# A change to a kernel

A Trainium2 kernel in raw Bass. Each change is traced through the code before it is run; then its result is given, and at the end why.

## The inputs

From the reference program:

~~~python
D_MODEL = 1024
BATCH = 1
SEQ = 512
DEPTH = 2
CHUNK = 64
EPS = 1e-6
D_RNN = 1536
RNN_BLOCKS = 16
BLOCK_W = D_RNN // RNN_BLOCKS
CONV_WIDTH = 4
LRU_C = 8.0
HEAD_DIM = 64
N_Q_HEADS = D_MODEL // HEAD_DIM
N_KV_HEADS = 2
GROUP = N_Q_HEADS // N_KV_HEADS
WINDOW = 128
WINDOW_CHUNKS = WINDOW // CHUNK
KEYS_PER_BLOCK = WINDOW_CHUNKS * CHUNK
NEG_INF = -1e30
D_FF = ((8 * D_MODEL // 3 + 255) // 256) * 256
kernel_name = "yoco_rglru_swa_sink_alibi_sandwich"
_drawn_inputs = setup_inputs
def setup_inputs(seed: int = 0) -> dict:
    key = jax.random.key(seed)
    ks = jax.random.split(key, 24)
    n_a = DEPTH // 2
    n_b = DEPTH - n_a
    f32 = jnp.float32
    nrm = lambda k, shape, fan: jax.random.normal(k, shape, f32) * fan ** -0.5
    gain = lambda k, shape: 1.0 + 0.05 * jax.random.normal(k, shape, f32)
    a0 = jax.random.uniform(ks[9], (n_a, D_RNN), f32, 0.9, 0.999)
    sig = a0 ** (1.0 / LRU_C)
    return {
        "x": jax.random.normal(ks[0], (BATCH, SEQ, D_MODEL), f32),
        "a_w_in": nrm(ks[1], (n_a, D_MODEL, 2 * D_RNN), D_MODEL),
        "a_conv_w": nrm(ks[2], (n_a, CONV_WIDTH, D_RNN), CONV_WIDTH),
        "a_conv_b": 0.01 * jax.random.normal(ks[3], (n_a, D_RNN), f32),
        "a_w_rg": nrm(ks[4], (n_a, RNN_BLOCKS, BLOCK_W, BLOCK_W), BLOCK_W),
        "a_b_rg": 0.01 * jax.random.normal(ks[5], (n_a, RNN_BLOCKS, BLOCK_W), f32),
        "a_w_ig": nrm(ks[6], (n_a, RNN_BLOCKS, BLOCK_W, BLOCK_W), BLOCK_W),
        "a_b_ig": 0.01 * jax.random.normal(ks[7], (n_a, RNN_BLOCKS, BLOCK_W), f32),
        "a_lam": jnp.log(sig / (1.0 - sig)),
        "a_w_out": nrm(ks[8], (n_a, D_RNN, D_MODEL), D_RNN),
        "kv_norm": gain(ks[10], (D_MODEL,)),
        "w_kv": nrm(ks[11], (D_MODEL, 2 * N_KV_HEADS * HEAD_DIM), D_MODEL),
        "b_w_q": nrm(ks[12], (n_b, D_MODEL, N_Q_HEADS * HEAD_DIM), D_MODEL),
        "b_sinks": jax.random.normal(ks[13], (n_b, N_Q_HEADS), f32),
        "b_w_o": nrm(ks[14], (n_b, N_Q_HEADS * HEAD_DIM, D_MODEL), N_Q_HEADS * HEAD_DIM),
        "ffn_w_gu": nrm(ks[15], (DEPTH, D_MODEL, 2 * D_FF), D_MODEL),
        "ffn_w_down": nrm(ks[16], (DEPTH, D_FF, D_MODEL), D_FF),
        "mix_pre": gain(ks[17], (DEPTH, D_MODEL)),
        "mix_post": gain(ks[18], (DEPTH, D_MODEL)),
        "ffn_pre": gain(ks[19], (DEPTH, D_MODEL)),
        "ffn_post": gain(ks[20], (DEPTH, D_MODEL)),
    }
def setup_inputs(seed=0):
    import zlib
    import numpy as np
    out = dict(_drawn_inputs(seed))
    spreads = {}
    factors = {'a_b_rg': 23.658, 'a_b_ig': 8.0}
    for name, (base, spread) in spreads.items():
        noise = np.random.default_rng([zlib.crc32(name.encode()), seed]).standard_normal(out[name].shape)
        drawn = base * np.exp(spread * noise) if base else spread * noise
        out[name] = __import__('jax').numpy.asarray(drawn.astype(out[name].dtype))
    for name, factor in factors.items():
        out[name] = (out[name] * factor).astype(out[name].dtype)
    return out
~~~

## The kernel

This version passes the check below. Parts that the changes do not touch are left out, as marked.

~~~python
import concourse.bass as bass
from concourse import mybir
from contextlib import ExitStack
F32 = mybir.dt.float32
F32R = mybir.dt.float32r
BF16 = mybir.dt.bfloat16
I32 = mybir.dt.int32
ALU = mybir.AluOpType
ACT = mybir.ActivationFunctionType
AX = mybir.AxisListType
P = 128
D, S, R, FF = 1024, 512, 1536, 2816
DC, RC, FC = D // P, R // P, FF // P
TC = S // P
BW = 96
HD, HEADS, CHUNK = 64, 16, 64
EPS = 1e-6
MASKED = 1e33
W_COLS = 1024
# ... lines 20 to 23 left out
T_KV = T_DN[0] + FC
T_K, T_V = T_KV, T_KV + 2
T_Q = T_KV + 2
Q_TILE = [T_KV + 1, T_KV + 3] + [T_Q + m for m in range(2, DC)]
T_O = T_Q + DC
# ... lines 29 to 31 left out
LAST_K = 4
RI_AT = [0, 256, 640 - 128]
# ... lines 34 to 36 left out
R_CONV_W, R_CONV_B, R_BRG, R_BIG, R_LAM, R_KV, R_Q, R_ROWS = 0, 48, 60, 72, 84, 96, 104, 112
START_PARTS = [(0, 0, 4), (0, 4, 8), (1, 0, 4), (1, 4, 8), (2, 0, 8), (3, 0, 8)]
PAIRS_H = HEADS // 2
# ... lines 40 to 50 left out
def raw_count(t):
    n = 0
    while t >= 0:
        n += 16 * dmas_of(t)
        t = raw_before(t)
    return n
# ... lines 57 to 65 left out
def trunk(nc, x, a_w_in, a_conv_w, a_conv_b, a_w_rg, a_b_rg, a_w_ig, a_b_ig, a_lam, a_w_out,
# ... lines 67 to 81 left out
    raw = sb("raw", [P, 4, W_COLS])
    w_hi = sb("w_hi", [P, 4, W_COLS], F32R)
    w_lo = sb("w_lo", [P, 4, W_COLS], F32R)
# ... lines 85 to 96 left out
    rnn = sb("rnn", [P, R_ROWS])
# ... lines 98 to 107 left out
    y_hi = sb("y_hi", [P, RC, S], F32R)
    y_lo = sb("y_lo", [P, RC, S], F32R)
# ... lines 110 to 113 left out
    t_i = sb("t_i", [P, 3, S])
# ... lines 115 to 117 left out
    gate = sb("gate", [P, 4, S], F32, at["work"])
# ... lines 119 to 135 left out
    v_diag = sb("v_diag", [P, 2 * TC, 2, CHUNK])
    v_hi = sb("v_hi", [P, 2 * TC, P], F32R)
# ... lines 138 to 157 left out
    with ExitStack() as ctx:
        ps = ctx.enter_context(nc.psum_tensor("ps", [P, 8, S], F32))
# ... lines 160 to 165 left out
        def turned_v(half):
            return bank(half).rearrange("p (c n) -> p c n", n=P)
        def sem(name):
            return ctx.enter_context(nc.semaphore(name))
# ... lines 170 to 174 left out
        raw_landed = [sem(f"raw_landed{s}") for s in range(4)]
# ... lines 176 to 187 left out
        raw_scaled = sem("raw_scaled")
        w_hi_ready = sem("w_hi_ready")
        w_lo_ready = sem("w_lo_ready")
        tiles_done = sem("tiles_done")
# ... lines 192 to 216 left out
        gelu_ready = sem("gelu_ready")
        state_ready = sem("state_ready")
        y_ready = sem("y_ready")
        yhi_ready = sem("yhi_ready")
        ylo_ready = sem("ylo_ready")
# ... lines 222 to 229 left out
        vdiag_ready = sem("vdiag_ready")
        khi_ready = sem("khi_ready")
        v_turned = sem("v_turned")
        vhi_ready = sem("vhi_ready")
# ... lines 234 to 256 left out
        def _(sp):
            def raw_free(t):
                if raw_before(t) >= 0:
                    sp.wait_ge(w_lo_ready, raw_before(t) + 1)
            def chunks(t, src):
                raw_free(t)
                dst = raw[:, t % 4, :].rearrange("p (k n) -> p k n", n=P)
                sp.dma_start(dst, src).then_inc(raw_landed[t % 4], 16)
            def rows(t, src):
                raw_free(t)
                sp.dma_start(raw[:, t % 4, :], src).then_inc(raw_landed[t % 4], 16)
# ... lines 268 to 271 left out
            def load_gates(t):
# ... lines 273 to 275 left out
                else:
                    sp.wait_ge(w_lo_ready, t - 8 + 1)
                for b, r0, n, k, p0 in ri_parts:
                    lo = RI_AT[k] + BW * b
                    sp.dma_start(ri_raw[p0:p0 + n, which, lo:lo + BW], rg_v[which][r0:r0 + n, b, g, :])\
                        .then_inc(ri_landed[which], 16)
            def load_gains(b):
                if b == 0:
                    sp.wait_ge(w_lo_ready, T_OUT)
                else:
                    sp.wait_ge(h_ready, TC * b)
                sp.dma_start(gpost[:, :], gain_post[b].broadcast_to([P, D])).then_inc(post_landed, 16)
                if b == 0 or b == 2:
                    if b == 2:
                        sp.wait_ge(hn_ready, TC)
                    sp.dma_start(gpre[:, :], gain_pre[b].broadcast_to([P, D])).then_inc(pre_landed, 16)
# ... lines 292 to 307 left out
            sp.dma_start(sinks_in[:, :], b_sinks[0:1, :].broadcast_to([P, HEADS])).then_inc(params_landed, 16)
# ... lines 309 to 317 left out
            def load_ffn(f):
# ... lines 319 to 322 left out
                for k in range(FC):
                    rows(T_DN[f] + k, dn_v[f][k])
            load_ffn(0)
            def load_queries(m):
                t = Q_TILE[m]
                raw_free(t)
                for g in range(2):
                    dst = raw[:, t % 4, :].rearrange("p (k n) -> p k n", n=P)[:, :, HD * g:HD * g + HD]
                    sp.dma_start(dst, q_v[:, :, g, m, :]).then_inc(raw_landed[t % 4], 16)
            chunks(T_K, kv_v[:, :, 0, :])
            load_queries(0)
            chunks(T_V, kv_v[:, :, 1, :])
            for m in range(1, DC):
                load_queries(m)
            for m in range(DC):
                t = T_O + m
                raw_free(t)
                for g in range(2):
                    sp.dma_start(raw[HD * g:HD * g + HD, t % 4, :], o_v[g, m, :, :]).then_inc(raw_landed[t % 4], 16)
# ... lines 342 to 347 left out
            for half in range(2):
                sp.wait_ge(h_ready, 4 * TC + half)
                cols = slice(half * S, half * S + S)
                sp.dma_start(out[0, S - P:S, cols], h[:, TC - 1, cols]).then_inc(out_stored, 16)
            sp.wait_ge(out_stored, 16 * (TC + 1))
        @block.gpsimd
        def _(pool):
# ... lines 355 to 361 left out
                                    pattern=[[-1, P]], channel_multiplier=1).then_inc(ident_ready, 1)
            nc.gpsimd.memset(ri_raw[:, :, :], 0.0).then_inc(zero_ready, 1)
            for n in range(HEADS):
                nc.gpsimd.memset(slopes[:, n:n + 1], -(2.0 ** (-8.0 * (n + 1) / HEADS)))
            nc.gpsimd.iota(dist_i[:, :], pattern=[[-1, WIN]], base=CHUNK, channel_multiplier=1)\
                .then_inc(consts_ready, 1)
# ... lines 368 to 407 stand in the diff
                if t >= T_END:
                    return
                if is_gate_tile(t):
                    which = t % 8 - R_TILE
                    act.wait_ge(ri_landed[which], 96 * (t // 8 + 1))
                elif T_KV <= t < T_O:
                    act.wait_ge(raw_scaled, scaled_index(t) + 1)
                else:
                    act.wait_ge(raw_landed[t % 4], raw_count(t))
                if t >= 4:
                    act.wait_ge(tiles_done, t - 3)
                if is_gate_tile(t):
                    nc.scalar.copy(w_hi[:, t % 4, 0:RI_COLS], ri_raw[:, t % 8 - R_TILE, :]).then_inc(w_hi_ready, 1)
                else:
                    nc.scalar.copy(w_hi[:, t % 4, :], raw[:, t % 4, :]).then_inc(w_hi_ready, 1)
# ... lines 423 to 427 left out
            def x_high(b, t):
                act.wait_ge(turned, TC * b + t + 1)
                nc.scalar.copy(x_hi[:, :, t * P:(t + 1) * P], turned_in(t)).then_inc(xhi_ready, 1)
# ... lines 431 to 437 left out
            def first_high(i):
                t, k0, k1 = START_PARTS[i]
                act.wait_ge(first_turned, i + 1)
                nc.scalar.copy(x_hi[:, k0:k1, t * P:(t + 1) * P], turned_in(t)[:, k0:k1, :]).then_inc(first_hi, 1)
            square_x(0)
            square_x(1)
            split_hi(0)
# ... lines 445 to 447 left out
            split_hi(1)
            square_x(3)
            first_high(4)
            split_hi(2)
# ... lines 452 to 454 left out
            def tanh_i(g):
                for j in range(3):
                    c = 3 * g + j
                    act.wait_ge(tiles_done, 8 * g + I_TILE + 1)
                    if g > 0:
                        act.wait_ge(ylo_ready, c - 2)
                    nc.scalar.activation(t_i[:, j, :], bank((12 * g + 9 + j) % 8), ACT.Tanh,
                                         bias=half_b[:, RC + c:RC + c + 1], scale=0.5).then_inc(ti_ready, 1)
            def tanh_r(g):
                for j in range(3):
# ... lines 465 to 467 left out
                    act.wait_ge(tiles_done, 8 * g + R_TILE + 1)
                    if g > 0:
                        act.wait_ge(state_ready, c - 2)
# ... lines 471 to 483 left out
            def xc_high(g, j):
                act.wait_ge(conv_ready, 3 * g + j + 1)
                nc.scalar.copy(xc_hi[:, j, :], xc[:, j, :]).then_inc(xchi_ready, 1)
            def gelu(g, j):
                c = 3 * g + j
                act.wait_ge(tiles_done, 8 * g + 3 + j + 1)
                if c >= 4:
                    act.wait_ge(y_ready, c - 3)
                nc.scalar.activation(gate[:, c % 4, :], bank((12 * g + 3 + j) % 8), ACT.Gelu_apprx_tanh)\
                    .then_inc(gelu_ready, 1)
            def y_high(g, j):
                c = 3 * g + j
                act.wait_ge(y_ready, c + 1)
                nc.scalar.copy(y_hi[:, c, :], t_i[:, j, :]).then_inc(yhi_ready, 1)
# ... lines 498 to 538 left out
            def boundary(b):
                n = last_tile[b]
                split_hi(n)
# ... lines 542 to 547 left out
                split_hi(n + 1)
                x_high(b, 1)
                split_hi(n + 2)
                pre(b, 2)
                split_hi(n + 3)
# ... lines 553 to 555 left out
                split_hi(n + 4)
                x_high(b, 3)
            boundary(0)
            def ffn(f):
                def silu(n):
                    act.wait_ge(tiles_done, T_GU[f] + 2 * n + 1)
                    nc.scalar.activation(hid_f[:, n, 1, :], bank(2 * n % 8), ACT.Silu).then_inc(silu_ready, 1)
                def hid_high(n):
                    act.wait_ge(hid_ready, FC * f + n + 1)
                    nc.scalar.copy(hid[:, n, 0, :], hid_f[:, n, 1, :]).then_inc(hidhi_ready, 1)
                for p in range(1, 2 * FC):
                    split_hi(T_GU[f] + p + 3)
# ... lines 568 to 571 left out
                for k in range(FC - LAST_K):
                    split_hi(T_DN[f] + k + 3)
# ... lines 574 to 577 left out
            act.wait_ge(tiles_done, T_KV + 1)
            act.wait_ge(kpad_ready, 1)
            nc.scalar.mul(k_hi[:, CHUNK:], bank(0), HD ** -0.5).then_inc(khi_ready, 1)
            split_hi(T_Q + 2)
            def q_high(m):
                act.wait_ge(tiles_done, Q_TILE[m] + 1)
                if m >= 2:
# ... lines 585 to 596 stand in the diff
                for j in js:
                    for g in range(2):
                        n = 2 * j + g
                        nc.scalar.activation(s_sb[:, m % 2, j, :, g, :], s_sb[:, m % 2, j, :, g, :], ACT.Exp,
                                             bias=sm[:, m % 2, 1, n:n + 1], accum_out=sm[:, m % 2, 3, n:n + 1])
                if js[-1] == TC - 1:
# ... lines 603 to 609 left out
            def p_high(m, odd):
                act.wait_ge(pt_ready, 2 * m + odd + 1)
                n = 4 * P - odd * CHUNK
                nc.scalar.copy(p_hi[:, odd, :, :].rearrange("p c n -> p (c n)")[:, 0:n], ps[:, odd, 0:n])\
                    .then_inc(phi_ready, 1)
            def o_high(m):
                act.wait_ge(o_ready, m + 1)
                nc.scalar.copy(o_hi[:, m, :], bank(3)).then_inc(ohi_ready, 1)
            for m in range(-1, PAIRS_H):
# ... lines 619 to 622 left out
                if m >= 0 and T_Q + m + 5 < T_O + 4:
                    split_hi(T_Q + m + 5)
                if m >= 0:
                    p_high(m, 0)
                    p_high(m, 1)
                if m + 1 < PAIRS_H:
                    exponentials(m + 1, [0, 1])
                if 0 <= m < PAIRS_H - 2:
# ... lines 631 to 636 stand in the diff
            boundary(2)
            ffn(1)
            split_hi(T_END - 1)
            for t in range(TC - 1):
                post(3, t)
            for half in range(2):
                act.wait_ge(last_acc, half + 1)
                nc.scalar.activation(junk[:, 0:S], bank(2 * TC - 2 + half), ACT.Square, scale=D ** -0.5,
# ... lines 645 to 653 left out
        def _(dve):
# ... lines 655 to 658 left out
            def split_lo(t):
                if t >= T_END:
                    return
                dve.wait_ge(w_hi_ready, t + 1)
                if t == 1:
                    dve.wait_ge(w_lo_ready, 1)
                if is_gate_tile(t):
                    v.tensor_tensor(w_lo[:, t % 4, 0:RI_COLS], ri_raw[:, t % 8 - R_TILE, :],
                                    w_hi[:, t % 4, 0:RI_COLS].bitcast(F32), ALU.subtract).then_inc(w_lo_ready, 1)
                else:
                    v.tensor_tensor(w_lo[:, t % 4, :], raw[:, t % 4, :], w_hi[:, t % 4, :].bitcast(F32), ALU.subtract)\
                        .then_inc(w_lo_ready, 1)
# ... lines 671 to 674 left out
            def x_low(b, t):
                dve.wait_ge(xhi_ready, TC * b + t + 1)
                cols = slice(t * P, (t + 1) * P)
                v.tensor_tensor(x_lo[:, :, cols], turned_in(t), x_hi[:, :, cols].bitcast(F32), ALU.subtract)\
                    .then_inc(xlo_ready, 1)
            def normalise_x(i):
# ... lines 681 to 688 left out
                v.scalar_tensor_tensor(out=work[:, t % 2, cols], in0=h[:, t, cols], scalar=r, in1=acc(3)[:, cols],
                                       op0=ALU.mult, op1=ALU.mult).then_inc(first_hn, 1)
            def first_low(i):
                t, k0, k1 = START_PARTS[i]
                dve.wait_ge(first_hi, i + 1)
                tok = slice(t * P, (t + 1) * P)
                v.tensor_tensor(x_lo[:, k0:k1, tok], turned_in(t)[:, k0:k1, :], x_hi[:, k0:k1, tok].bitcast(F32),
                                ALU.subtract).then_inc(first_lo, 1)
# ... lines 697 to 707 left out
            v.tensor_copy(rnn[:, :], ps[:, 3, 0:R_ROWS]).then_inc(rnn_ready, 1)
            dve.wait_ge(rnn_ready, 1)
            lam = rnn[:, R_LAM:R_LAM + RC]
            v.tensor_scalar(sp_t[:, 3, :], lam, -1.0, 0.0, ALU.mult, ALU.max)
            then(v.tensor_scalar(sp_t[:, 2, :], lam, -1.0, None, ALU.mult))
            v.tensor_tensor(sp_t[:, 0, :], sp_t[:, 2, :], lam, ALU.max).then_inc(lam_abs, 1)
            split_lo(3)
            def parameters():
                v.tensor_scalar(half_b[:, :], rnn[:, R_BRG:R_BRG + 2 * RC], 0.5, None, ALU.mult)
# ... lines 717 to 719 left out
                then(v.tensor_tensor(sp_t[:, 1, :], sp_t[:, 1, :], sp_t[:, 0, :], ALU.mult))
                then(v.tensor_tensor(sp_t[:, 2, :], sp_t[:, 1, :], sp_t[:, 1, :], ALU.mult))
                then(v.tensor_scalar(sp_t[:, 0, :], sp_t[:, 2, :], 1.0 / 15, 1.0 / 13, ALU.mult, ALU.add))
                for n in (11, 9, 7, 5, 3, 1):
                    then(v.tensor_tensor(sp_t[:, 0, :], sp_t[:, 0, :], sp_t[:, 2, :], ALU.mult))
                    then(v.tensor_scalar(sp_t[:, 0, :], sp_t[:, 0, :], 1.0 / n, None, ALU.add))
                then(v.tensor_tensor(sp_t[:, 0, :], sp_t[:, 0, :], sp_t[:, 1, :], ALU.mult))
                then(v.tensor_scalar(sp_t[:, 0, :], sp_t[:, 0, :], 2.0, None, ALU.mult))
                then(v.tensor_tensor(sp_t[:, 0, :], sp_t[:, 0, :], sp_t[:, 3, :], ALU.add))
                v.tensor_scalar(sp2[:, :], sp_t[:, 0, :], 2.0, None, ALU.mult)
                v.tensor_scalar(sp4[:, :], sp_t[:, 0, :], -4.0, None, ALU.mult)
# ... lines 731 to 735 left out
                then(v.tensor_scalar(dist_n[:, :], dist[:, 1, :], -1.0, None, ALU.mult))
                then(v.tensor_tensor(dist[:, 1, :], dist[:, 1, :], dist_n[:, :], ALU.max))
                v.memset(dist[0:CHUNK, 1, 2 * CHUNK:], MASKED)
                then(v.memset(dist[CHUNK:P, 1, 0:CHUNK], MASKED))
                v.tensor_copy(dist[:, 0, :], dist[:, 1, :])
                then(v.tensor_copy(dist[:, 2, :], dist[:, 1, :]))
                v.memset(dist[:, 0, 0:CHUNK], MASKED).then_inc(params_ready, 1)
            def with_gate(g):
                for j in range(3):
                    dve.wait_ge(ti_ready, 3 * g + j + 1)
                    v.scalar_tensor_tensor(out=t_i[:, j, :], in0=t_i[:, j, :], scalar=1.0, in1=xc[:, j, :],
                                           op0=ALU.add, op1=ALU.mult).then_inc(gated_xc, 1)
            def recurrence(g, j):
                c = 3 * g + j
                dve.wait_ge(roots_ready, c + 1)
                v.scalar_tensor_tensor(out=t_u[:, j, :], in0=e_u[:, j, :], scalar=1.0, in1=t_u[:, j, :],
                                       op0=ALU.add, op1=ALU.mult)
                then(v.scalar_tensor_tensor(out=root[j], in0=e_u[:, j, :], scalar=1.0, in1=root[j],
                                            op0=ALU.add, op1=ALU.mult))
                v.tensor_scalar(t_u[:, j, :], t_u[:, j, :], -1.0, 1.0, ALU.mult, ALU.add)
# ... lines 756 to 761 stand in the diff
                dve.wait_ge(tiles_done, 8 * g + j + 1)
                if g > 0:
                    dve.wait_ge(gated_xc, c - 2)
                tap = R_CONV_W + RC * 3 + c
                then(v.tensor_scalar(xc[:, j, :], src, rnn[:, tap:tap + 1], rnn[:, R_CONV_B + c:R_CONV_B + c + 1],
                                     ALU.mult, ALU.add))
                for back in (1, 2, 3):
                    tap = R_CONV_W + RC * (3 - back) + c
                    ins = v.scalar_tensor_tensor(out=xc[:, j, back:], in0=src[:, 0:S - back], scalar=rnn[:, tap:tap + 1],
                                                 in1=xc[:, j, back:], op0=ALU.mult, op1=ALU.add)
# ... lines 772 to 775 left out
            def xc_low(g, j):
                dve.wait_ge(xchi_ready, 3 * g + j + 1)
                v.tensor_tensor(xc_lo[:, j, :], xc[:, j, :], xc_hi[:, j, :].bitcast(F32), ALU.subtract)\
                    .then_inc(xclo_ready, 1)
            for g in range(5):
                t = 8 * g
                if g > 0:
                    split_lo(t + 3)
                split_lo(t + 4)
# ... lines 785 to 790 left out
                split_lo(t + 5)
                if g < 4:
                    conv(g, 1)
                    xc_low(g, 0)
                split_lo(t + 6)
                if g < 4:
                    conv(g, 2)
# ... lines 798 to 812 stand in the diff
                if t == 0:
                    dve.wait_ge(post_landed, 16 * (b + 1))
                then(v.scalar_tensor_tensor(out=work[:, 0, :], in0=acc(t), scalar=r, in1=gpost[:, :], op0=ALU.mult,
                                            op1=ALU.mult))
                v.tensor_tensor(h[:, t, :], h[:, t, :], work[:, 0, :], ALU.add).then_inc(h_ready, 1)
            def after_pre(b, t):
# ... lines 819 to 821 left out
                if b == 1:
                    v.tensor_scalar(work[:, 1, :], h[:, t, :], r, None, ALU.mult).then_inc(hn_ready, 1)
# ... lines 824 to 826 left out
                v.scalar_tensor_tensor(out=work[:, 1, :], in0=h[:, t, :], scalar=r, in1=gpre[:, :], op0=ALU.mult,
                                       op1=ALU.mult).then_inc(hn_ready, 1)
            def boundary(b):
                n = last_tile[b]
                split_lo(n)
# ... lines 832 to 838 left out
                split_lo(n + 1)
                after_pre(b, 2)
                split_lo(n + 2)
                after_post(b, 3)
                x_low(b, 2)
                split_lo(n + 3)
                after_pre(b, 3)
                split_lo(n + 4)
                x_low(b, 3)
            boundary(0)
            def ffn(f):
                def gated(n):
                    dve.wait_ge(tiles_done, T_GU[f] + 2 * n + 2)
                    dve.wait_ge(silu_ready, FC * f + n + 1)
                    v.tensor_tensor(hid_f[:, n, 1, :], hid_f[:, n, 1, :], bank(2 * n % 8 + 1), ALU.mult)\
                        .then_inc(hid_ready, 1)
                def hid_low(n):
                    dve.wait_ge(hidhi_ready, FC * f + n + 1)
                    v.tensor_tensor(hid[:, n, 1, :], hid_f[:, n, 1, :], hid[:, n, 0, :].bitcast(F32), ALU.subtract)\
                        .then_inc(hidlo_ready, 1)
                for p in range(1, 2 * FC):
                    split_lo(T_GU[f] + p + 3)
# ... lines 861 to 863 left out
                        hid_low(p // 2 - 1)
                for k in range(FC - LAST_K):
                    split_lo(T_DN[f] + k + 3)
                    if k == 0:
                        gated(FC - 1)
                    if k == 1:
# ... lines 870 to 875 stand in the diff
            def q_low(m):
# ... lines 877 to 888 stand in the diff
                for g in range(2):
                    head = m + PAIRS_H * g
                    src = ps[:, 4 + 2 * pair + g, 0:2 * WIN].rearrange("p (c w) -> p c w", w=CHUNK)
                    into = s_sb[:, m % 2, js, :, :, :].rearrange("p j c g w -> p (j c) g w")[:, :, g, :]
                    away = dist[:, pair:pair + 2, :].rearrange("p j (c w) -> p (j c) w", w=CHUNK)
                    ins = v.scalar_tensor_tensor(out=into, in0=away, scalar=slopes[:, head:head + 1], in1=src,
                                                 op0=ALU.mult, op1=ALU.add)
                ins.then_inc(s_read, 1)
            def row_max(m):
# ... lines 898 to 903 left out
                v.tensor_scalar(sm[:, b, 1, :], sm[:, b, 0, :], -1.0, None, ALU.mult)
                v.tensor_tensor(sm[:, b, 2, :], sink, sm[:, b, 0, :], ALU.subtract).then_inc(max_ready, 1)
            def divided(m):
# ... lines 907 to 911 left out
                for j in range(TC):
                    ins = v.tensor_scalar(s_sb[:, b, j, :, 0, :], s_sb[:, b, j, :, 0, :], sm[:, b, 5, 2 * j:2 * j + 1], None,
                                          ALU.mult)
                ins.then_inc(p0_ready, 1)
            def p_low(m, odd):
                dve.wait_ge(phi_ready, 2 * m + odd + 1)
                n = 4 * P - odd * CHUNK
                v.tensor_tensor(p_lo[:, odd, :, :].rearrange("p c n -> p (c n)")[:, 0:n], ps[:, odd, 0:n],
                                p_hi[:, odd, :, :].rearrange("p c n -> p (c n)")[:, 0:n].bitcast(F32), ALU.subtract)\
                    .then_inc(plo_ready, 1)
            def o_low(m):
                dve.wait_ge(ohi_ready, m + 1)
                v.tensor_tensor(o_lo[:, m, :], bank(3), o_hi[:, m, :].bitcast(F32), ALU.subtract).then_inc(olo_ready, 1)
# ... lines 925 to 935 stand in the diff
                    o_low(m - 1)
                if m + 1 < PAIRS_H:
                    biased(m + 1, 0)
# ... lines 939 to 952 stand in the diff
            ffn(1)
            split_lo(T_END - 1)
            for t in range(TC - 1):
                after_post(3, t)
            for half in range(2):
                dve.wait_ge(last_sq, half + 1)
                cols = slice(half * S, half * S + S)
                v.tensor_tensor(work[:, 1, cols], bank(2 * TC - 2 + half), gpost[:, cols], ALU.mult)\
# ... lines 961 to 963 left out
            for half in range(2):
                cols = slice(half * S, half * S + S)
                v.scalar_tensor_tensor(out=h[:, TC - 1, cols], in0=work[:, 1, cols], scalar=r, in1=h[:, TC - 1, cols],
                                       op0=ALU.mult, op1=ALU.add).then_inc(h_ready, 1)
        @block.tensor
        def _(pe):
# ... lines 970 to 973 left out
            def tile_ready(t):
                pe.wait_ge(w_lo_ready, t + 1)
            def columns(t, b, ks=range(DC), tok=slice(0, S)):
                for k in ks:
                    cols = slice(k * P, k * P + P)
                    ins = products(ps[:, b, tok], w_hi[:, t % 4, cols], w_lo[:, t % 4, cols], x_hi[:, k, tok],
                                   x_lo[:, k, tok], k == 0, k == DC - 1)
                return ins
            def rows(t, tok, hi, lo, first, final, halves=(0, 1)):
                for half in halves:
                    n = slice(half * S, half * S + S)
                    nc.tensor.matmul(bank(2 * tok + half), hi, w_hi[:, t % 4, n], start=first, stop=False)
                    nc.tensor.matmul(bank(2 * tok + half), hi, w_lo[:, t % 4, n], start=False, stop=False)
                for half in halves:
                    n = slice(half * S, half * S + S)
                    ins = nc.tensor.matmul(bank(2 * tok + half), lo, w_hi[:, t % 4, n], start=False, stop=final)
                return ins
            def turn(b, t, src):
                pe.wait_ge(hn_ready, TC * b + t + 1)
                for k in range(DC):
                    ins = nc.tensor.transpose(turned_in(t)[:, k, :], src[:, k * P:(k + 1) * P], ident[:, :])
                ins.then_inc(turned, 1)
            def token_half(b, i, first_tile, half):
                t = first_tile + i
                if half == 0:
                    tile_ready(t)
                pe.wait_ge(xlo_ready, TC * b + 2 * half + 2)
# ... lines 1001 to 1008 stand in the diff
                        if k == 0:
                            bank_free(t)
                        tok = slice(t * P, (t + 1) * P)
                        ins = rows(first_tile + k, t, hi(k)[:, tok], lo(k)[:, tok], k == 0, False)
                    ins.then_inc(tiles_done, 1)
            def drain(b, t, ks, first_tile, n_tiles, hi, lo, k_ready):
                tok = slice(t * P, (t + 1) * P)
                for k in ks:
                    if t == 0:
                        tile_ready(first_tile + k)
                        k_ready(k)
                    ins = rows(first_tile + k, t, hi(k)[:, tok], lo(k)[:, tok], False, k == n_tiles - 1)
                    if t == TC - 1:
                        ins.then_inc(tiles_done, 1)
                    if k == n_tiles - 1:
                        if t == TC - 1:
                            pe.wait_ge(tiles_done, first_tile + n_tiles)
# ... lines 1026 to 1028 left out
            def boundary(b, first_tile, n_tiles, hi, lo, k_ready):
                k0 = n_tiles - LAST_K
                args = (first_tile, n_tiles, hi, lo, k_ready)
                drain(b, 0, range(k0, n_tiles), *args)
                drain(b, 1, range(k0, n_tiles), *args)
                if b == 3:
                    drain(b, 2, range(k0, n_tiles), *args)
                    for half in range(2):
                        tok = slice(S - P, S)
                        for k in range(k0, n_tiles):
                            ins = rows(first_tile + k, TC - 1, hi(k)[:, tok], lo(k)[:, tok], False, k == n_tiles - 1,
# ... lines 1040 to 1044 left out
                drain(b, 2, range(k0 + 2, n_tiles), *args)
                drain(b, 3, range(k0, k0 + 2), *args)
                turn(b, 1, work[:, 1, :])
                drain(b, 3, range(k0 + 2, n_tiles), *args)
                t = first_tile + n_tiles
                token_half(b, 0, t, 0)
                turn(b, 2, work[:, 1, :])
                token_half(b, 1, t, 0)
                token_half(b, 2, t, 0)
                turn(b, 3, work[:, 1, :])
# ... lines 1055 to 1061 stand in the diff
                ins = nc.tensor.matmul(bank(6 + half), ones_row[:, :], gain_row[:, half * S:half * S + S], start=True,
                                       stop=True)
            ins.then_inc(gain_spread, 1)
            def first_turn(i):
                t, k0, k1 = START_PARTS[i]
                pe.wait_ge(first_hn, i + 1)
                for k in range(k0, k1):
                    ins = nc.tensor.transpose(turned_in(t)[:, k, :], work[:, t % 2, k * P:(k + 1) * P], ident[:, :])
                ins.then_inc(first_turned, 1)
            def first_half(i):
                tile_ready(i)
                for part in range(2):
                    pe.wait_ge(first_lo, 3 + part)
                    columns(i, i, range(4 * part, 4 * part + 4), slice(0, S // 2))
# ... lines 1076 to 1083 left out
            nc.tensor.transpose(ps[:, 3, 0:R_ROWS], r_rows[0:R_ROWS, :], ident[0:R_ROWS, 0:R_ROWS]).then_inc(rows_ready, 1)
            pe.wait_ge(first_lo, 6)
            for i in range(3):
                columns(i, i, tok=slice(S // 2, S)).then_inc(tiles_done, 1)
            def gate_bank_free(n, g):
# ... lines 1089 to 1095 left out
                sem_of = [conv_ready, gelu_ready, tr_ready, ti_ready][j // 3]
                pe.wait_ge(sem_of, 3 * before + j % 3 + 1)
            def block_gates(g, which):
                t = 8 * g + R_TILE + which
                tile_ready(t)
                if which == 0:
                    pe.wait_ge(xclo_ready, 3 * g + 3)
                for m in range(3):
# ... lines 1104 to 1106 left out
                    for k in ks:
                        cols = slice(RI_AT[k] + P * m, RI_AT[k] + P * m + P)
                        ins = products(bank(n % 8), w_hi[:, t % 4, cols], w_lo[:, t % 4, cols],
                                       xc_hi[:, k, :], xc_lo[:, k, :], k == ks[0], k == ks[-1])
                ins.then_inc(tiles_done, 1)
            for g in range(4):
                for p in range(6):
                    if g == 0 and p < 3:
                        continue
                    tile_ready(8 * g + p)
                    gate_bank_free(12 * g + p, g)
                    columns(8 * g + p, (12 * g + p) % 8).then_inc(tiles_done, 1)
                block_gates(g, 0)
                block_gates(g, 1)
            def out_bank_free(t):
                if t == 0:
                    pe.wait_ge(gelu_ready, RC)
                elif t == 1:
                    pe.wait_ge(tr_ready, RC)
                else:
                    pe.wait_ge(ti_ready, RC - 2 if t == 2 else RC)
# ... lines 1128 to 1134 stand in the diff
                for n in range(2, FC):
                    if n >= 4:
                        pe.wait_ge(hid_ready, FC * f + n - 3)
                    for u in range(2):
                        t = T_GU[f] + 2 * n + u
                        tile_ready(t)
                        columns(t, 2 * n % 8 + u).then_inc(tiles_done, 1)
# ... lines 1142 to 1147 left out
                down(2 * f + 1, *args, [2, 3, 0, 1], gu_bank_free, hid_ready_for)
                boundary(2 * f + 1, *args, hid_ready_for)
            ffn(0)
            def turn_v():
                pe.wait_ge(vdiag_ready, 1)
                for half in range(2):
                    for c in range(4):
                        src = v_diag[:, 4 * half + c, :, :].rearrange("p g n -> p (g n)")
                        ins = nc.tensor.transpose(turned_v(half)[:, c, :], src, ident[:, :])
                    ins.then_inc(v_turned, 1)
            def scores(m):
# ... lines 1159 to 1163 left out
                for pair in range(2):
                    for j in (2 * pair, 2 * pair + 1):
                        qs, keys = slice(j * P, (j + 1) * P), slice(j * P, j * P + WIN)
                        for n, (a, k) in enumerate(((q_hi, k_hi), (q_hi, k_lo), (q_lo, k_hi))):
                            for g in range(2):
                                head = slice(HD * g, HD * g + HD)
                                into = ps[:, 4 + 2 * pair + g, (j % 2) * WIN:(j % 2) * WIN + WIN]
                                ins = nc.tensor.matmul(into, a[head, m % 2, qs], k[head, keys], start=n == 0, stop=n == 2)
                    ins.then_inc(s_ready, 1)
            def queries(m, ks):
                if ks[0] == 0:
                    tile_ready(Q_TILE[m])
                    if m > 2:
                        pe.wait_ge(qlo_ready, m)
                ins = columns(Q_TILE[m], Q_BANK[m], ks)
                if ks[-1] == DC - 1:
                    ins.then_inc(tiles_done, 1)
            def turn_p(m):
# ... lines 1182 to 1188 left out
                def turn_part(c, rows, j, part):
                    n = rows.stop - rows.start
                    col = (c // 2) * P + (CHUNK if n == CHUNK and rows.start == 0 else 0)
                    src = s_sb[rows, b, j, part, :, :].rearrange("p g w -> p (g w)")
                    return nc.tensor.transpose(ps[:, c % 2, col:col + n], src, ident[rows, rows])
                for j in range(TC):
                    ins = turn_part(2 * j + 1, slice(CHUNK, P), j, 2)
                ins.then_inc(pt_half, 1)
                for j in range(TC):
                    ins = turn_part(2 * j, slice(0, P), j, 1)
                ins.then_inc(pt_ready, 1)
                pe.wait_ge(pt_half, m + 1)
                for j in range(1, TC):
                    ins = turn_part(2 * j - 1, slice(0, CHUNK), j, 0)
                ins.then_inc(pt_ready, 1)
            def values(m):
                if m > 0:
                    pe.wait_ge(olo_ready, m)
                for odd in range(2):
                    pe.wait_ge(plo_ready, 2 * m + odd + 1)
                    for i in range(TC):
                        c = 2 * i + odd
                        n = min(P, S - c * CHUNK)
                        into = ps[:, 3, c * CHUNK:c * CHUNK + n]
                        nc.tensor.matmul(into, v_hi[:, c, :], p_hi[:, odd, i, 0:n], start=c == 0, stop=False,
                                         skip_group_check=True)
                        nc.tensor.matmul(into, v_hi[:, c, :], p_lo[:, odd, i, 0:n], start=False, stop=False,
                                         skip_group_check=True)
                        ins = nc.tensor.matmul(into, v_lo[:, c, :], p_hi[:, odd, i, 0:n], start=False, stop=bool(odd),
                                               skip_group_check=True)
                ins.then_inc(o_ready, 1)
            def o_rows(k, t, halves=(0, 1)):
# ... lines 1221 to 1226 stand in the diff
            scores(1)
            turn_p(0)
            queries(2, range(5, DC))
            values(0)
            for m in range(1, PAIRS_H - 2):
                scores(m + 1)
                queries(m + 2, range(0, 5))
                turn_p(m)
                queries(m + 2, range(5, DC))
                values(m)
            m = PAIRS_H - 2
            scores(m + 1)
            turn_p(m)
            pe.wait_ge(s_read, 2 * PAIRS_H)
            pe.wait_ge(olo_ready, 4)
            for k in range(DC - LAST_K):
                tile_ready(T_O + k)
                o_rows(k, 2)
            values(m)
            for k in range(DC - LAST_K):
                o_rows(k, 3)
            turn_p(m + 1)
            pe.wait_ge(qlo_ready, PAIRS_H)
            for k in range(DC - LAST_K):
# ... lines 1251 to 1254 left out
            o_args = (T_O, DC, lambda k: o_hi[:, k, :], lambda k: o_lo[:, k, :])
            for k in range(DC - LAST_K):
                o_rows(k, 0)
                if k == 0:
                    o_ready_for(DC - 1)
                o_rows(k, 1, (1,)).then_inc(tiles_done, 1)
# ... lines 1261 to 1278 left out
~~~

## The check

Each version is built for the chip and then run in the instruction-level simulator with its race detector on. The run must end, and the outputs must be finite and agree with the reference within bounds. A version can fail by a data race, a semaphore race, a deadlock, NaN or inf, wrong values, a read of memory that it has not written, or a refusal by the build. The simulator fills memory that was never written with NaN and refuses most reads of bytes that still belong to an earlier tile. The race detector takes semaphore waits and drains, with what follows from them, as order. Queue order serves between TensorE's matmuls and transposes, except in the row-tile case below; on another engine it does not order a compute instruction's write after an earlier compute instruction's read, whatever the distance. It also counts as data races, when nothing orders them, two engines on one PSUM bank and 32-partition quadrant, reads included; two matmuls from different row tiles of one tiling mode into one bank and quadrant; and two Pool instructions in which different Q7 cores both read or both write the same 16 partitions, the cores being counted from each operand's start partition. A wait on an engine's compute instruction covers its earlier compute instructions. Most reads of SBUF or PSUM bytes last written under another tensor's name are refused, padding included.

## Change 1, to the kernel above

~~~diff
--- before.py
+++ after.py
@@ -368,40 +368,18 @@
             pool.wait_ge(w_hi_ready, 1)
             nc.gpsimd.tensor_tensor(w_lo[:, 0, :], raw[:, 0, :], w_hi[:, 0, :].bitcast(F32), ALU.subtract)\
                 .then_inc(w_lo_ready, 1)
-            for c in range(RC):
-                j = c % 3
-                pool.wait_ge(gelu_ready, c + 1)
-                pool.wait_ge(state_ready, c + 1)
-                nc.gpsimd.tensor_tensor(t_i[:, j, :], t_i[:, j, :], gate[:, c % 4, :], ALU.mult).then_inc(y_ready, 1)
-                pool.wait_ge(yhi_ready, c + 1)
-                nc.gpsimd.tensor_tensor(y_lo[:, c, :], t_i[:, j, :], y_hi[:, c, :].bitcast(F32), ALU.subtract)\
-                    .then_inc(ylo_ready, 1)
             def scale_rows(t):
                 pool.wait_ge(raw_landed[t % 4], raw_count(t))
                 col = R_KV if t in (T_K, T_V) else R_Q
                 tile = raw[:, t % 4, :].rearrange("p (k n) -> p k n", n=P)
                 gains = rnn[:, col:col + DC].rearrange("p (k o) -> p k o", o=1).broadcast_to([P, DC, P])
                 nc.gpsimd.tensor_tensor(tile, tile, gains, ALU.mult).then_inc(raw_scaled, 1)
-            def split_lo(t):
-                pool.wait_ge(w_hi_ready, t + 1)
-                nc.gpsimd.tensor_tensor(w_lo[:, t % 4, :], raw[:, t % 4, :], w_hi[:, t % 4, :].bitcast(F32),
-                                        ALU.subtract).then_inc(w_lo_ready, 1)
             for t in range(T_KV, T_Q + 2):
                 scale_rows(t)
             pool.wait_ge(acc_ready, 2 * TC)
             nc.gpsimd.memset(v_diag[:, :, :, :], 0.0)
             nc.gpsimd.memset(k_hi[:, 0:CHUNK].bitcast(F32), 0.0)
             nc.gpsimd.memset(k_lo[:, 0:CHUNK].bitcast(F32), 0.0).then_inc(kpad_ready, 1)
-            scale_rows(T_Q + 2)
-            scale_rows(T_Q + 3)
-            pool.wait_ge(w_lo_ready, T_Q + 2)
-            split_lo(T_Q + 2)
-            split_lo(T_Q + 3)
-            scale_rows(T_Q + 4)
-            for t in range(T_Q + 4, T_O + 4):
-                split_lo(t)
-                if t + 1 < T_O:
-                    scale_rows(t + 1)
         @block.scalar
         def _(act):
             def split_hi(t):
@@ -585,12 +563,11 @@
                     act.wait_ge(s_ready, 2 * (m - 2) + 2)
                 nc.scalar.copy(q_hi[:, m % 2, :], bank(Q_BANK[m])).then_inc(qhi_ready, 1)
             q_high(0)
-            split_hi(T_Q + 3)
-            split_hi(T_Q + 4)
             q_high(1)
-            for half in range(2):
-                act.wait_ge(v_turned, half + 1)
-                nc.scalar.copy(v_hi[:, 4 * half:4 * half + 4, :], turned_v(half)).then_inc(vhi_ready, 1)
+            def v_high():
+                for half in range(2):
+                    act.wait_ge(v_turned, half + 1)
+                    nc.scalar.copy(v_hi[:, 4 * half:4 * half + 4, :], turned_v(half)).then_inc(vhi_ready, 1)
             def exponentials(m, js):
                 if js[0] == 0:
                     act.wait_ge(max_ready, m + 1)
@@ -631,6 +608,10 @@
                     q_high(m + 2)
                 if m + 1 < PAIRS_H:
                     exponentials(m + 1, [2, 3])
+                if m == -1:
+                    v_high()
+                    split_hi(T_Q + 3)
+                    split_hi(T_Q + 4)
             o_high(PAIRS_H - 1)
             for t in range(T_O + 4, T_O + DC - 1):
                 split_hi(t)
@@ -756,6 +737,16 @@
                 then(v.tensor_tensor(root[j], root[j], t_i[:, j, :], ALU.mult))
                 v.tensor_tensor_scan(t_i[:, j, :], t_u[:, j, :], root[j], 0.0, ALU.mult, ALU.add)\
                     .then_inc(state_ready, 1)
+            def gated_state(g, j):
+                c = 3 * g + j
+                dve.wait_ge(gelu_ready, c + 1)
+                dve.wait_ge(state_ready, c + 1)
+                v.tensor_tensor(t_i[:, j, :], t_i[:, j, :], gate[:, c % 4, :], ALU.mult).then_inc(y_ready, 1)
+            def y_low(g, j):
+                c = 3 * g + j
+                dve.wait_ge(yhi_ready, c + 1)
+                v.tensor_tensor(y_lo[:, c, :], t_i[:, j, :], y_hi[:, c, :].bitcast(F32), ALU.subtract)\
+                    .then_inc(ylo_ready, 1)
             def conv(g, j):
                 c = 3 * g + j
                 src = bank((12 * g + j) % 8)
@@ -798,15 +789,22 @@
                     xc_low(g, 1)
                 if g > 0:
                     recurrence(g - 1, 0)
+                    gated_state(g - 1, 0)
                 split_lo(t + 7)
                 if g < 4:
                     xc_low(g, 2)
                 if g > 0:
+                    y_low(g - 1, 0)
                     recurrence(g - 1, 1)
+                    gated_state(g - 1, 1)
                 split_lo(t + 8)
                 if g > 0:
+                    y_low(g - 1, 1)
                     recurrence(g - 1, 2)
+                    gated_state(g - 1, 2)
                 split_lo(t + 9)
+                if g > 0:
+                    y_low(g - 1, 2)
                 split_lo(t + 10)
             def after_post(b, t):
                 r = reciprocal(post_at(b, t))
@@ -870,6 +868,13 @@
                         hid_low(FC - 1)
             ffn(0)
             boundary(1)
+            def scale_rows(t):
+                dve.wait_ge(raw_landed[t % 4], raw_count(t))
+                tile = raw[:, t % 4, :].rearrange("p (k n) -> p k n", n=P)
+                gains = rnn[:, R_Q:R_Q + DC].rearrange("p (k o) -> p k o", o=1).broadcast_to([P, DC, P])
+                v.tensor_tensor(tile, tile, gains, ALU.mult).then_inc(raw_scaled, 1)
+            dve.wait_ge(raw_scaled, 4)
+            scale_rows(T_Q + 2)
             dve.wait_ge(khi_ready, 1)
             v.scalar_tensor_tensor(out=k_lo[:, CHUNK:], in0=bank(0), scalar=HD ** -0.5, in1=k_hi[:, CHUNK:].bitcast(F32),
                                    op0=ALU.mult, op1=ALU.subtract).then_inc(klo_ready, 1)
@@ -877,12 +882,8 @@
                 dve.wait_ge(qhi_ready, m + 1)
                 v.tensor_tensor(q_lo[:, m % 2, :], bank(Q_BANK[m]), q_hi[:, m % 2, :].bitcast(F32), ALU.subtract)\
                     .then_inc(qlo_ready, 1)
+            scale_rows(T_Q + 3)
             q_low(0)
-            dve.wait_ge(tiles_done, T_V + 1)
-            for g in range(2):
-                head = slice(HD * g, HD * g + HD)
-                ins = v.tensor_copy(v_diag[head, :, g, :], ps[head, 2, :].rearrange("p (c n) -> p c n", n=CHUNK))
-            ins.then_inc(vdiag_ready, 1)
             def biased(m, pair):
                 dve.wait_ge(s_ready, 2 * m + pair + 1)
                 js = slice(2 * pair, 2 * pair + 2)
@@ -925,11 +926,21 @@
             biased(0, 0)
             biased(0, 1)
             row_max(0)
+            dve.wait_ge(tiles_done, T_V + 1)
+            for g in range(2):
+                head = slice(HD * g, HD * g + HD)
+                ins = v.tensor_copy(v_diag[head, :, g, :], ps[head, 2, :].rearrange("p (c n) -> p c n", n=CHUNK))
+            ins.then_inc(vdiag_ready, 1)
+            split_lo(T_Q + 2)
             q_low(1)
             for half in range(2):
                 dve.wait_ge(vhi_ready, half + 1)
                 v.tensor_tensor(v_lo[:, 4 * half:4 * half + 4, :], turned_v(half),
                                 v_hi[:, 4 * half:4 * half + 4, :].bitcast(F32), ALU.subtract).then_inc(v_ready, 1)
+            split_lo(T_Q + 3)
+            scale_rows(T_Q + 4)
+            scale_rows(T_Q + 5)
+            split_lo(T_Q + 4)
             for m in range(PAIRS_H):
                 divided(m)
                 if m >= 1:
@@ -939,14 +950,18 @@
                     biased(m + 1, 1)
                     if m + 2 < PAIRS_H:
                         row_max(m + 1)
+                if m + 2 == PAIRS_H:
+                    split_lo(T_O + 3)
                 p_low(m, 0)
                 p_low(m, 1)
                 if m + 2 == PAIRS_H:
                     row_max(m + 1)
                 if m + 2 < PAIRS_H:
                     q_low(m + 2)
+                    split_lo(T_Q + 5 + m)
+                if T_Q + 6 + m < T_O:
+                    scale_rows(T_Q + 6 + m)
             o_low(PAIRS_H - 1)
-            dve.wait_ge(w_lo_ready, T_O + 4)
             for t in range(T_O + 4, T_O + DC - 1):
                 split_lo(t)
             boundary(2)
@@ -1001,8 +1016,18 @@
                 ins = columns(t, i, tok=slice(half * S // 2, (half + 1) * S // 2))
                 if half == 1:
                     ins.then_inc(tiles_done, 1)
-            def down(b, first_tile, n_tiles, hi, lo, order, bank_free, k_ready):
-                for k in range(n_tiles - LAST_K):
+            def down(b, first_tile, n_tiles, hi, lo, order, bank_free, k_ready, ahead=0):
+                for t in (order if ahead else []):
+                    bank_free(t)
+                    for k in range(ahead):
+                        if t == order[0]:
+                            tile_ready(first_tile + k)
+                            k_ready(k)
+                        tok = slice(t * P, (t + 1) * P)
+                        ins = rows(first_tile + k, t, hi(k)[:, tok], lo(k)[:, tok], k == 0, False)
+                        if t == order[-1]:
+                            ins.then_inc(tiles_done, 1)
+                for k in range(ahead, n_tiles - LAST_K):
                     tile_ready(first_tile + k)
                     k_ready(k)
                     for t in order:
@@ -1055,7 +1080,10 @@
                 token_half(b, 3, t, 0)
                 token_half(b, 0, t, 1)
                 token_half(b, 1, t, 1)
-                token_half(b, 2, t, 1)
+                if b == 1:
+                    columns(t + 2, 2, range(5), slice(S // 2, S))
+                else:
+                    token_half(b, 2, t, 1)
             pe.wait_ge(ident_ready, 1)
             pe.wait_ge(gain_landed, 16)
             for half in range(2):
@@ -1128,7 +1156,7 @@
             def y_ready_for(k):
                 pe.wait_ge(ylo_ready, k + 1)
             out_args = (T_OUT, RC, lambda k: y_hi[:, k, :], lambda k: y_lo[:, k, :])
-            down(0, *out_args, [0, 1, 2, 3], out_bank_free, y_ready_for)
+            down(0, *out_args, [0, 1, 2, 3], out_bank_free, y_ready_for, 3)
             boundary(0, *out_args, y_ready_for)
             def ffn(f):
                 token_half(2 * f, 3, T_GU[f], 1)
@@ -1221,6 +1249,7 @@
                 tok = slice(t * P, (t + 1) * P)
                 return rows(T_O + k, t, o_hi[:, k, tok], o_lo[:, k, tok], k == 0, False, halves)
             scores(0)
+            columns(T_V, 2, range(5, DC), slice(S // 2, S)).then_inc(tiles_done, 1)
             token_half(1, 3, T_KV, 1)
             turn_v()
             queries(2, range(0, 5))
~~~

### Trace

1. Hunks in order.
- Pool loses the product and `y_lo` loop over `RC`, its `split_lo`, and `scale_rows` from `T_Q + 2` on.
- ACT: `q_high(1)` comes earlier; `v_high()` and `split_hi(T_Q + 3)`, `(T_Q + 4)` move to the end of the trip `m == -1`.
- DVE gains `gated_state` and `y_low` (`t_i`, `gate`, `y_hi`, `y_lo`, `y_ready`, `ylo_ready`) between recurrences.
- DVE gains `scale_rows` (`raw`, `raw_scaled`) and `split_lo(T_Q+2..T_O+3)`; the `v_diag` copy moves after `row_max(0)`; the wait for `w_lo_ready` `T_O + 4` goes.
- PE: `down` gets `ahead`, 3 for `T_OUT`. Tile `T_V`, second half, bank 2, is cut into k 0..4 in `boundary(1)` and k 5..7 after `scores(0)`.

2. Who splits each tile once? With B = `T_KV`, `T_Q` = B+2 and `T_O` = B+10. DVE's `boundary(1)` ends at `split_lo(n + 4)`; `ffn(0)` reaches `T_DN`+20, so n = B-1 and the last is B+3 = `T_Q`+1. Then come `T_Q`+2, +3, +4. In the loop, `T_Q + 5 + m` for m 0..5 gives `T_Q`+5 to +10 = `T_O`+2, and m = 6 gives `T_O + 3`. The later loop starts at `T_O + 4`. The sequence has no gap or repeat, and from tile 1 on one engine raises `w_lo_ready`, which also replaces the removed wait.

3. Who scales each tile? Pool does B..B+3, 4 increments. DVE waits `raw_scaled, 4`, then does `T_Q`+2, +3, +4, +5, and at m = 0, 1 `T_Q`+6, +7. `T_Q`+8 = `T_O` fails the test. Increments 5..10 are ordered behind Pool's four, so no wait can be met by either engine's increment. `scaled_index` is not printed, but the tile order is unchanged.

4. Are the DVE operands legal? `tile` is [128, 8, 128] in SBUF and `gains` is a step-0 broadcast from `rnn`; both start at partition 0, so they share a quadrant. A repeated source is a read only. `split_lo` later reads the scaled `raw` after `w_hi_ready`, which ACT raises after waiting for `raw_scaled`. That closes the same-engine read-after-write, which the Trainium skill's VectorE page says needs a semaphore.

5. What did Pool's removed waits order? Pool's `rnn` read now comes with only `raw_landed`. SP issues tile B after `raw_free`, a `w_lo_ready` wait met by DVE long after `v.tensor_copy(rnn...)`. The order holds. The `v_diag` and `k_hi` memsets still wait for `acc_ready, 2 * TC`.

6. `gated_state`: the scan writes `t_i`, and `dve.wait_ge(state_ready, c + 1)` stands before the read. `gelu_ready` covers `gate`. ACT's `y_high` waits `y_ready`, and `y_low` waits `yhi_ready`, so the product has landed. `tanh_i` overwrites `t_i` after `ylo_ready, c - 2`, which for c = 3g+j is exactly (g-1, j). `gelu` overwrites slot c%4 after `y_ready, c - 3`. Counts agree.

7. `gate` shares bytes with `work`. DVE later writes `work` in `after_post`; is its own `gate` read finished? `y_low(3, 2)` waited for `yhi_ready` 12, hence for `y_ready` 12. The write after read is ordered by that wait.

8. Can DVE block on `y_low(g-1, 0)` before `recurrence(g-1, 1)`? It needs ACT's `y_high(g-1, 0)`. A cycle would follow if ACT did `tanh_r(g)` first, since its j = 1 waits for `state_ready` 3g-1, or if it did `gelu(g, 2)` first, waiting for `y_ready` 3g-1. The latter was already forbidden, because Pool produced `y_ready` c+1 only after `yhi_ready` c. For `tanh_r` the ACT order (lines 498 to 538) is left out, so no cycle can be shown. Tiles t+6 and t+7 are split before this `y_low`, so `split_hi` up to t+10 could run ahead without harm.

9. `down(0, ..., 3)`. At t = 0 PE waits tiles 32, 33, 34 and `ylo_ready` 1..3. `split_lo(34)` is g = 3's last, needing `tiles_done` 31 (tile 30); `ylo_ready` 3 comes from g = 1. At t = 3 it waits `ti_ready` 12, whose `tanh_i` needs `tiles_done` 32 and `ylo_ready` 9, both from g = 3 or earlier. Three increments follow in order 32, 33, 34. Weight slots 0..2 stay held; tile 35 uses slot 3, and `split_hi(36)` waits for `tiles_done` 33. Bank frees at t = 0..3 cover all eight banks, so skipping `if k == 0` later loses nothing.

10. Tile `T_V`: k 0..4 starts with `start` in bank 2 on columns 256..511. Half 0 in that bank is complete, so clearing the bits costs nothing. `scores(0)` writes banks 4 to 7, then k 5..7 finishes and increments. `tiles_done` goes B+1, B+2, B+3 (`T_V`), B+4, matching every waiter. Its xlo wait is the one in `token_half(b, 0, t, 1)`, `TC*b + 4`.

11. Start of attention, for a cycle. DVE: scale `T_Q`+2, `k_lo`, scale `T_Q`+3, `q_low(0)`. Those loads need `w_lo_ready` B+1 and B+2, already met. PE `scores(0)` then runs; DVE does biased and `row_max(0)`, waits B+3, copies `v_diag`. ACT: `split_hi(T_Q+2)`, `q_high(0)`, `q_high(1)` (needs B+4, which PE reaches without more DVE work), exponentials, `v_high`. PE's `turn_v` overwrites banks 0 and 1 after `vdiag_ready`, and that covers `k_lo`, `q_low(0)` and the bank 2 copy. DVE `split_lo(T_Q+2)`, `q_low(1)`, `v_lo` follow. No cycle.

12. Then `split_lo(T_Q+3)` meets ACT's `split_hi(T_Q+3)`, which needs `raw_scaled` 6, already given. `split_hi(T_Q+4)` needs the seventh, which DVE gives before `split_lo(T_Q+4)`. ACT at m = 0 splits `T_Q`+5, scaled already; at m = 1 `T_Q`+6, scaled at the end of DVE's m = 0. Its load needs `w_lo_ready` `T_Q`+3.

13. Middle and last trips. PE at m needs tile `T_Q`+m+2, while DVE has passed `T_Q`+m+4. At m = 6 PE wants `T_O`+3 before `values(6)`; DVE splits it before `p_low(6, 0)`, and ACT's part needs `tiles_done` `T_O`, given by `queries(7)` at m = 5. The `turn_p(6)` on which `p_high` depends precedes `o_rows`. No cycle.

14. Does `turn_p(0)` overwrite banks 0 and 1 while `v_lo` reads them? Its waits are left out (1182 to 1188). `v_lo` still precedes `divided(0)`, so a `p0_ready` wait would cover it.

15. No fault follows from the printed lines. The riskiest new access is DVE's `y_low` between recurrences, closed for data by `dve.wait_ge(yhi_ready, c + 1)`; its deadlock question rests on unseen ACT order. The forecast is a pass.

Verdict before the run: it passes the check (chance of passing: 77 in 100).

### Result

The version passed the check. It also gave the right result on a Trainium2 chip.

## Why change 1 passed

A near version deadlocked:

~~~text
DeadlockException: Deadlock detected!
simulate(): machine quiescent with 35 timeline(s) still parked — deadlock:
  core 0 I-1572: parked on SemWait { wait: SyncWait { sync_type: semaphore, id: 185, ant_name: Some("o_ready"), wait_mode: sem_ge_imm, wait_value: Some(7), wait_reg: None }, receive_overhead_ns: 8 }
  core 0 I-3072: parked on SemWait { wait: SyncWait { sync_type: semaphore, id: 186, ant_name: Some("ohi_ready"), wait_mode: sem_ge_imm, wait_value: Some(7), wait_reg: None }, receive_overhead_ns: 7 }
[cut]
~~~

From that version to this one:

~~~diff
--- before.py
+++ after.py
@@ -941,4 +941,5 @@
             scale_rows(T_Q + 4)
             scale_rows(T_Q + 5)
+            split_lo(T_Q + 4)
             for m in range(PAIRS_H):
                 divided(m)
@@ -950,4 +951,6 @@
                     if m + 2 < PAIRS_H:
                         row_max(m + 1)
+                if m + 2 == PAIRS_H:
+                    split_lo(T_O + 3)
                 p_low(m, 0)
                 p_low(m, 1)
@@ -956,5 +959,5 @@
                 if m + 2 < PAIRS_H:
                     q_low(m + 2)
-                split_lo(T_Q + 4 + m)
+                    split_lo(T_Q + 5 + m)
                 if T_Q + 6 + m < T_O:
                     scale_rows(T_Q + 6 + m)
~~~

The place most easily broken is the end of the attention loop. PE runs `turn_p(6)`, then `tile_ready(T_O + k)` for k 0..3, and only then `values(6)`. Tile `T_O + 3` therefore needs `w_lo_ready` at `T_O + 4` before `o_ready` can reach 7.

In this version DVE gives it at m = 6 through `if m + 2 == PAIRS_H: split_lo(T_O + 3)`, ahead of `p_low(6, 0)` and of the m = 7 trip. ACT's high part comes at m = 6 from `split_hi(T_Q + m + 5)`. The early `split_lo(T_Q + 4)` and the index `T_Q + 5 + m` keep the tiles in order, reaching `T_O + 2` at m = 5.

The near version used `split_lo(T_Q + 4 + m)` at the end of each trip, so `T_O + 3` fell at m = 7, behind `o_low(6)`. `o_low(6)` waits for `ohi_ready` 7, `o_high(6)` waits for `o_ready` 7, and `values(6)` stood behind `tile_ready(T_O + 3)`. The message shows the waits on `o_ready` 7 and `ohi_ready` 7; PE's wait on `w_lo_ready` is read from the code, its line being cut or unprinted.

The rule comes from the code: each engine's program meets its waits in order, so a cycle of such waits never clears.

The trace in hindsight. The forecast was right. Step 13 decided it: it placed the split of `T_O + 3` before `p_low(6, 0)`, saw that PE wants that tile before `values(6)`, and checked ACT's part and `turn_p(6)`. Step 2 supplied the tile count. Step 15 ranked `y_low` as the riskiest access, although the near failure lay in step 13's place. Step 8 left the `tanh_r` order open on left-out ACT lines, and step 14 left the waits of `turn_p` open; the simulator run settles both for the checker. The given chip result was right.

To carry over. When work that another engine waits for is moved into an in-order loop, check on the last trips that each item is produced before the loop's own wait on a result which that consumer yields only after using the item.
